# A change to a kernel

A Trainium2 kernel in Tile. Each change is traced through the code before it is run; then its result is given, and at the end why.

## The inputs

From the reference program:

~~~python
D_MODEL = 1024
BATCH = 1
SEQ = 256
DEPTH = 2
CHUNK = 64
GLA_HEADS = 4
GLA_DK = 64
GLA_DV = 128
GLA_RANK = 16
GLA_TAU = 16.0
RET_HEADS = 4
RET_DK = 128
RET_DV = 128
ROPE_BASE = 10000.0
D_FF = 2816
N_EXPERTS = 8
TOP_K = 2
D_FF_EXPERT = 1408
EPS = 1e-6
GLA_QK = GLA_HEADS * GLA_DK
GLA_V = GLA_HEADS * GLA_DV
RET_QK = RET_HEADS * RET_DK
RET_V = RET_HEADS * RET_DV
MIX_WIDTH = GLA_V + RET_V
IN_SPLITS = (GLA_QK, GLA_QK, GLA_V, GLA_V, GLA_RANK, RET_QK, RET_QK, RET_V, RET_V)
IN_WIDTH = sum(IN_SPLITS)
N_DENSE = (DEPTH + 1) // 2
N_MOE = DEPTH // 2
F32 = jnp.float32
CTX_LEN = 256
GRID_W = 64
MLA_HEADS = 8
QK_NOPE_DIM = 64
QK_ROPE_DIM = 32
QK_HEAD_DIM = QK_NOPE_DIM + QK_ROPE_DIM
V_HEAD_DIM = 64
Q_LORA_RANK = 256
KV_LORA_RANK = 128
MLA_OUT = MLA_HEADS * V_HEAD_DIM
CONV_DIM = 512
CONV_K = 3
D_IN = Q_LORA_RANK + KV_LORA_RANK + QK_ROPE_DIM + 3 * CONV_DIM
KV_COL_START = Q_LORA_RANK
KV_COL_END = Q_LORA_RANK + KV_LORA_RANK + QK_ROPE_DIM
N_MOD = 9
def setup_inputs(seed=0):
    out = dict(first_inputs(seed))
    for name, value in second_inputs(seed + 1).items():
        if name != "x":
            out[name + "_2"] = value
    return out
def setup_inputs(seed=0):
    import zlib
    import numpy as np
    out = dict(_drawn_inputs(seed))
    spreads = {}
    factors = {'norm_mix_g': 3.209,
     'norm_ffn_g': 2.944,
     'gla_b_alpha': 4.683,
     'gla_norm_g': 8.0,
     'ret_gn_g': 4.386,
     'ret_gn_b': 4.281,
     'ctx_2': 3.833,
     'b_ada_2': 3.21,
     'q_norm_w_2': 8.0,
     'kv_norm_w_2': 8.0}
    for name, (base, spread) in spreads.items():
        noise = np.random.default_rng([zlib.crc32(name.encode()), seed]).standard_normal(out[name].shape)
        drawn = base * np.exp(spread * noise) if base else spread * noise
        out[name] = __import__('jax').numpy.asarray(drawn.astype(out[name].dtype))
    for name, factor in factors.items():
        out[name] = (out[name] * factor).astype(out[name].dtype)
    return out
~~~

## The kernel

This version passes the check below. Parts that the changes do not touch are left out, as marked.

~~~python
import math
from collections import deque
import numpy as np
import concourse.bacc as bacc
import concourse.bass as bass
import concourse.tile as tile
from concourse import mybir
from concourse.bass_utils import run_bass_kernel_spmd
F32 = mybir.dt.float32
F32R = mybir.dt.float32r
I32 = mybir.dt.int32
BF16 = mybir.dt.bfloat16
AF = mybir.ActivationFunctionType
ALU = mybir.AluOpType
AX = mybir.AxisListType
P = 128
D = 1024
EPS = 1e-6
MARGIN = 0.2
TUNE = {
    "a0": (3, 4, 0), "b0": (3, 1.5, 1), "a1": (3, 1.5, 1), "moe": (-100, -1, 1, (0.5, 7)), "c0": (1, 2.5, 0), "d0": (1, 0.5, 0),
    "e0": (1, 4, 1), "c1": (2, 0, 0), "d1": (1, 1.5, 0), "e1": (3, 0, 0),
}
BFP = [True, True]
SEG = [8, 8]
PLAN = [(1, 0, 5), (1, 1, 5), (1, 1, 4), (2, 0, 7), (2, 1, 3)]
NEXP = 8
ATT_SCALE = 1.0 / math.sqrt(96)
INS = [
    "x", "c", "positions", "ada_w", "ada_b", "norm_mix_g", "norm_ffn_g", "w_in", "gla_w_alpha",
    "gla_b_alpha", "gla_norm_g", "ret_gn_g", "ret_gn_b", "w_out", "ffn_w1", "ffn_w3", "ffn_w2",
    "router_w", "moe_w1", "moe_w3", "moe_w2", "final_g", "c_2", "ctx_2", "c_ctx_2", "w_ada_2",
    "b_ada_2", "norm_w_2", "w_ffn1_in_2", "w_ffn1_out_2", "w_ffn2_in_2", "w_ffn2_out_2", "w_in_2",
    "q_norm_w_2", "kv_norm_w_2", "w_uq_2", "w_ukv_2", "conv_w_2", "w_out_2", "final_norm_w_2",
]
ROWS = [
    ("ada_b", 96), ("norm_mix_g", 16), ("norm_ffn_g", 16),
    ("b_ada_2", 144), ("norm_w_2", 48), ("c", 8), ("c_2", 8), ("c_ctx_2", 8), ("gla_norm_g", 8),
    ("ret_gn_g", 8), ("ret_gn_b", 8), ("final_g", 8), ("q_norm_w_2", 4), ("kv_norm_w_2", 2),
    ("conv_w_2", 24), ("final_norm_w_2", 8),
]
ROW0 = {}
_n = 0
for _name, _k in ROWS:
    ROW0[_name] = _n
    _n += _k
NROWS = _n
C_ID, C_SGN, C_INVF, C_CS = 0, 128, 129, 130
CP_W = 130 + 256
B_D, B_CUM128, B_CUM64, B_SUF64, B_SUF128 = 0, 1024, 1152, 1280, 1344
B_STRICT, B_IOTA, B_LT, B_MASK = 1472, 1600, 1728, 1792
CB_W = 1920
# ... lines 53 to 69 left out
    same = (s // 64) == (tt // 64)
# ... lines 71 to 87 left out
    def __getattr__(self, n):
        return self
    def __call__(self, *a, **k):
        return self
    def __getitem__(self, i):
        return self
    def __enter__(self):
        return self
    def __exit__(self, *a):
        return False
    def __gt__(self, o):
        return self
class Timed:
    SETS = {"Silu": "silu", "Exp": "ln", "Ln": "ln", "Sin": "sin"}
    def __init__(self, nc):
        self.real = nc
        self.pe = self.dve = self.act = self.dma = 0.0
        self.q = {"sync": 0.0, "gpsimd": 0.0, "scalar": 0.0}
        self.table = None
        self.cells = {}
        self.tensor, self.vector, self.scalar, self.gpsimd, self.sync = (
            self._Engine(self, e) for e in ("tensor", "vector", "scalar", "gpsimd", "sync"))
    def __getattr__(self, n):
        return getattr(self.real, n)
    def save(self):
        return (self.pe, self.dve, self.act, self.dma, dict(self.q), self.table, {k: list(v) for k, v in self.cells.items()})
    def load(self, s):
        self.pe, self.dve, self.act, self.dma, self.q, self.table, self.cells = s
    def span(self, ap):
        if not hasattr(ap, "tensor") or str(ap.space) not in ("SB", bass.MemoryType.PSUM):
            return ()
        dims = ap.ap
        lo = ap.offset % dims[0][0]
        hi = lo + sum(st * (n - 1) for st, n in list(dims)[1:])
        tag = ap.tensor.tag
        get = self.cells.setdefault
        return [get((tag, i), [0.0, None, 0.0]) for i in range(lo // 128, hi // 128 + 1)]
    def ready(self, ap):
        return max([c[0] for c in self.span(ap)], default=0.0)
    def run(self, eng, t, cost, outs, ins, tail=0.0):
# ... lines 128 to 131 left out
        for c in co:
            t = max(t, c[0] + (0.0 if c[1] == eng else 0.15), c[2] + 0.15 if eng != "pe" else c[2] + 0.1)
        e = t + cost
        for c in ci:
# ... lines 136 to 139 left out
    class _Engine:
        def __init__(self, top, name):
            self.top, self.name, self.eng = top, name, getattr(top.real, name)
        def __getattr__(self, n):
# ... lines 144 to 147 left out
            def g(*a, **k):
# ... lines 149 to 171 left out
                if name == "tensor":
                    r = n == "matmul" and a[1].dtype == F32R
                    cost = 0.0025 + size / 2400 if r else 0.03 + size / 2400 if a[1].dtype == BF16 else max(0.22, size / 600) if n == "matmul" else 0.11
                    top.pe = top.run("pe", top.pe, cost, [o], ins)
                elif name == "vector":
                    if n == "tensor_reduce":
                        size = max(size, 512)
                    top.dve = top.run("dve", top.dve, (0.13 if n == "scalar_tensor_tensor" else 0.07) + 1.04e-3 * size, [o], ins)
                elif name == "scalar":
                    fn = (a[2] if len(a) > 2 else k.get("func"))
# ... lines 182 to 189 left out
class Stream:
    R = 3
    N = 4
    def __init__(self, plan=None):
        self.dry = plan is None
        self.plan = [] if plan is None else plan
        self.g = 0
    def bind(self, nc, raw, whi, wlo, tensors):
# ... lines 198 to 206 left out
        self.pieces = None
        self.look = 1.5
        self.ahead = 1
        self.upto = 3
        self.until = 0.0
        self.width = 256
    def rawview(self, j):
        name, idx, r0, nb, c0, n, kind = self.plan[j]
        s = self.rslot[j]
        return self.raw[:, s * 2048:s * 2048 + nb * n].rearrange("p (k n) -> p k n", k=nb)
    def dma(self, j):
        name, idx, r0, nb, c0, n, kind = self.plan[j]
        w = self.t[name]
        for i in idx:
            w = w[i]
        src = w[r0:r0 + nb * P, c0:c0 + n].rearrange("(k p) n -> p k n", p=P)
        self.nc.sync.dma_start(self.rawview(j), src)
    def slot(self, s):
        o = (s % self.N) * 2048
        return self.whi[:, o:o + 2048], self.wlo[:, o:o + 2048]
    def split(self, j):
        nc = self.nc
        name, idx, r0, nb, c0, n, kind = self.plan[j]
        raw = self.rawview(j)
        hi, lo = self.slot(j)
        def two(dst, src):
            h, l = dst(hi), dst(lo)
            nc.scalar.activation(h, src, AF.Copy)
            nc.vector.tensor_tensor(out=l, in0=src, in1=h.bitcast(F32), op=ALU.subtract)
# ... lines 236 to 293 left out
    def use(self, j):
        name, idx, r0, nb, c0, n, kind = self.plan[j]
        return nb * n / 128 * 3 * self.width / 2400
    def need(self, j):
        return self.until + sum(self.use(i) for i in range(self.g, j))
    def lend(self, on):
        if self.dry or on == self.lent:
            return
        self.lent = on
        if not on:
            self.free.append(self.R)
        elif self.R in self.free:
            self.free.remove(self.R)
            self.last_busy = False
        else:
            self.last_busy = True
    def get(self, *key):
# ... lines 311 to 316 left out
        self.pump(must=j)
        self.until = max(self.until, self.nc.pe) + self.use(j)
        nb, n, kind = key[3], key[5], key[6]
        assert self.split_i > j, key
# ... lines 321 to 324 left out
    def done(self, h):
        if self.dry:
            return
        self.freed[h[2]] = True
        self.pump()
class Kern:
    def __init__(self, nc, tc, t, stream, pool, psum, raw, dump=None):
        self.nc, self.tc, self.t, self.S, self.pool, self.raw = nc, tc, t, stream, pool, raw
        self.dumpf = dump
        self.held = set()
        self.ada_bank = True
        self.steps = deque()
# ... lines 337 to 339 left out
        self.banks = [psum.tile([P, 512], F32, name=f"bank{i}") for i in range(8)]
# ... lines 341 to 343 left out
    def dump(self, name, ap):
        if self.dumpf is not None:
            self.dumpf(self.nc, name, ap)
    def pb(self, hold=False):
        for _ in range(8):
            i = self.bi
            self.bi = (self.bi + 1) % 8
            if i not in self.held and (i < 7 or not self.ada_bank):
                break
        else:
            raise AssertionError("no free bank")
        if hold:
            self.held.add(i)
        b = self.banks[i]
        return (b, i) if hold else b
    def T_(self, tag, n, dt=F32):
        return self.pool.tile([P, n], dt, tag=tag, name=tag)
    def mm3(self, out, a, b, start, stop):
        mm = self.nc.tensor.matmul
        mm(out, a[0], b[0], start=start, stop=False, skip_group_check=True)
        mm(out, a[0], b[1], start=False, stop=False, skip_group_check=True)
        mm(out, a[1], b[0], start=False, stop=stop, skip_group_check=True)
    def mm(self, out, a, b, start=True, stop=True):
        self.nc.tensor.matmul(out, a, b, start=start, stop=stop, skip_group_check=True)
    def tr(self, out, in_):
        self.nc.tensor.transpose(out, in_, self.ident)
    def col(self, name, i):
        return self.cols[:, ROW0[name] + i:ROW0[name] + i + 1]
    def stt(self, out, in0, scalar, in1, op0, op1):
        self.nc.vector.scalar_tensor_tensor(out=out, in0=in0, scalar=scalar, in1=in1, op0=op0, op1=op1)
    def tt(self, out, a, b, op):
        self.nc.vector.tensor_tensor(out=out, in0=a, in1=b, op=op)
    def hilo(self, hi, lo, src):
        self.nc.scalar.activation(hi, src, AF.Copy)
        self.tt(lo, src, hi.bitcast(F32), ALU.subtract)
    def act(self, out, in_, f, **k):
        self.nc.scalar.activation(out, in_, f, **k)
    def rsqrt_from(self, out, ps, scale):
        self.act(out, ps, AF.Ln, scale=scale, bias=self.eps)
        self.act(out, out, AF.Exp, scale=-0.5)
    def lnset(self):
        self.nc.scalar.preload_act_table_set("natural_log_exp_and_others")
    def ada_init(self, early):
        self.ada_vecs = [(1, l, v) for l in range(2) for v in range(6)] + [(2, l, v) for l in range(2) for v in range(9)]
        first, rest = self.ada_vecs[:2], self.ada_vecs[2:]
        self.ada_chunks = [(vec, hc, ch) for hc in range(2) for ch in range(4) for vec in (first[1], first[0])]
        self.ada_chunks += [(vec, hc, ch) for vec in rest for hc in range(2) for ch in range(4)]
        self.ada_view = early + [self.raw[:, Stream.R * 2048 + i * 1024:Stream.R * 2048 + (i + 1) * 1024] for i in range(2)]
        self.ada_slot = [None] * len(self.ada_chunks)
        self.ring0 = len(early)
        self.ada_free = deque(range(len(self.ada_view)))
        self.ring_on = True
        self.ada_i = 0
        self.ada_d = 0
        self.ada_hold = self.ada_upto(2, 0, 1)
        self.ada_pend = []
        self.starting = True
        self.rowt = self.T_("S2", 512)
        self.ada_acc, self.ada_row = [], None
        self.ada_bf = self.ada_stage = None
        self.ada_kk = 0
        self.ada_k = 0
        self.credit = self.rate = 0.0
        self.limit = 0
        self.left, self.segs = 1e9, []
        self.nmod = 0
        self.ada_dma()
    def ada_done(self, i):
        if i >= 16 or self.ada_slot[i] >= self.ring0 or self.ada_d < 16:
            self.ada_free.append(self.ada_slot[i])
            if not self.ring_on:
                self.ring(False)
    def ring(self, on):
        self.ring_on = on
        if on:
            self.S.lend(True)
        elif all(i in self.ada_free for i in (self.ring0, self.ring0 + 1)):
            self.S.lend(False)
            self.S.pump(False)
    def ada_more(self, tag):
        a = self.T_(tag, 2048)
        self.ada_free.extend(range(len(self.ada_view), len(self.ada_view) + 2))
        self.ada_view += [a[:, 0:1024], a[:, 1024:2048]]
        self.ada_dma()
    def ada_less(self):
        n = self.ring0 + 2
        assert len(self.ada_free) == len(self.ada_view) - self.ring0
        del self.ada_view[n:]
        self.ada_free = deque(i for i in self.ada_free if i < n)
    def ada_tile(self, tag):
        t = self.T_(tag, 2048)
        self.accs = [t[:, i * 512:(i + 1) * 512] for i in range(4)]
    def ada_dma(self):
        while self.ada_d < self.ada_hold:
            i = self.ada_d
            sl = next((sl for sl in self.ada_free if i < 16 or sl >= self.ring0 + 2 or self.ring_on and (self.S.dry or self.S.lent and not self.S.last_busy)), None)
            if sl is None:
                return
# ... lines 442 to 444 left out
            w = self.t["ada_w" if b == 1 else "w_ada_2"][l]
            c0 = v * 1024 + hc * 512
            src = w[ch * 256:(ch + 1) * 256, c0:c0 + 512].rearrange("(k p) n -> p k n", p=P)
            eng = self.nc.sync if i < 16 else self.nc.gpsimd
            eng.dma_start(self.ada_view[sl].rearrange("p (k n) -> p k n", k=2), src)
            self.ada_d += 1
    def ada_conds(self, b, l, v):
        if b == 1:
            return ["c"]
        return ["c_2", "c_ctx_2"] if (l == 0 or v < 5) else ["c_2"]
    def ada_first(self):
        i = self.ada_i
# ... lines 457 to 468 left out
        if ch == 3:
            row = self.Tt[0:1, 0:512]
            self.act(row, self.row0[0][0:1, :], AF.Copy)
            self.held.discard(self.row0[1])
            self.ada_pend.append((vec, hc, 0, None, row, None))
    def ada_step(self, pe=False):
        i = self.ada_i
        while self.ada_i == i:
            self.ada_sub(pe)
    def ada_sub(self, pe=False):
        i = self.ada_i
        if self.ada_chunks[i][0] == (1, 0, 0):
# ... lines 481 to 485 left out
        if ch == 0 and kk == 0:
            if len(self.ada_pend) + len(conds) > 4:
                self.ada_reduce()
            self.ada_acc = [None] * len(conds)
            self.ada_row = None
        self.ada_dma()
        assert self.ada_d > i
        w = self.ada_view[self.ada_slot[i]].rearrange("p (k n) -> p k n", k=2)
        m = len(conds)
        if pe:
            one = self.ada_row is None
            if one:
                self.ada_row = self.pb(hold=True)
            o = self.sidx[conds[0]] + ch * 2
            for kk in range(kk, 2):
                self.mm(self.ada_row[0][0:m, :], self.silu[:, o + kk:o + kk + 8 * m - 7:8], w[:, kk, :], one and kk == 0, ch == 3 and kk == 1)
        else:
            for ci, cn in enumerate(conds):
# ... lines 504 to 517 left out
        self.ada_kk = 0
        self.ada_done(i)
        self.ada_i += 1
        self.ada_dma()
        if ch == 3:
            row = None
            if self.ada_row is not None:
                if any(p[4] is not None for p in self.ada_pend):
                    self.ada_reduce()
                row = self.rowt[0:m, :]
                self.act(row, self.ada_row[0][0:m, :], AF.Copy)
                self.held.discard(self.ada_row[1])
                self.ada_row = None
            parts = [None] * m
            if self.ada_bf is not None and row is None:
                if any(p[5] is not None for p in self.ada_pend):
                    self.ada_reduce()
                parts = [[self.ada_bf[:, (ci * 3 + w) * 512:(ci * 3 + w + 1) * 512] for w in range(3)] for ci in range(m)]
            for ci, a in enumerate(self.ada_acc):
                self.ada_pend.append((vec, hc, ci, a, row, parts[ci]))
            if parts[0] is not None:
                self.ada_stage = self.ada_split(list(zip(self.ada_acc, parts)))
                next(self.ada_stage)
        elif self.ada_stage is not None:
            self.ada_stage = next(self.ada_stage, None) and self.ada_stage
    def ada_parts(self, on):
        self.ada_bf = None
        if on:
            self.ada_bf = self.T_("A1", 4096, BF16)
            self.ada_one = self.ada_bf[:, 3072:3073]
            self.act(self.ada_one, self.ones[:, 0:1], AF.Copy)
    def ada_split(self, accs):
        for a, p in accs:
            self.act(p[0], a, AF.Copy)
        yield 1
        for a, p in accs:
            self.tt(a, a, p[0], ALU.subtract)
            self.act(p[1], a, AF.Copy)
        yield 1
        for a, p in accs:
            self.tt(p[2], a, p[1], ALU.subtract)
    def ada_ready(self):
        if self.ada_stage is not None:
            return 1e9
        return max(self.nc.ready(a) for p in self.ada_pend for a in ([p[3]] if p[5] is None else p[5]) + [p[4]] if a is not None)
    def ada_reduce(self):
        pend = self.ada_pend
        while self.ada_stage is not None:
            self.ada_stage = next(self.ada_stage, None) and self.ada_stage
        for n, (vec, hc, ci, acc, row, parts) in enumerate(pend):
            for j in range(4):
                o = self.banks[7][:, n * 4 + j:n * 4 + j + 1]
                if parts is not None:
                    for w in range(3):
                        self.mm(o, parts[w][:, j * P:(j + 1) * P], self.ada_one, w == 0, w == 2)
# ... lines 573 to 595 left out
        self.ada_pend = []
    def ada_upto(self, b, l, v):
        if (b, l, v) == (1, 0, 0):
            return 16
        return (self.ada_vecs.index((b, l, v)) + 1) * 8
    def tick(self, n=1.0, fill=True):
        self.outc += 1
        while self.steps and self.steps[0][0] <= self.outc:
            self.steps.popleft()[1]()
        self.credit += self.rate * n
        self.left -= n
        if self.left <= 0:
            self.ada_seg()
        if fill:
            self.fill()
    def ada_plan(self, *segs):
        self.segs = list(segs)
        self.left = 0.0
        self.ada_seg()
    def ada_seg(self):
        if not self.segs:
            return
        weight, vec = self.segs.pop(0)
        self.limit = self.ada_upto(*vec)
        self.credit = 0.0
        self.rate = max(0, self.limit - self.ada_i) / weight
        self.left = weight
    def fill(self):
        nc = self.nc
        self.S.pump()
        if self.S.dry or self.starting:
            return
        if self.ada_pend and nc.pe > self.ada_ready() + MARGIN:
            self.ada_reduce()
        while self.ada_i < self.ada_hold:
            self.ada_dma()
            i = self.ada_i
            if self.ada_d <= i:
                break
            there = nc.ready(self.ada_view[self.ada_slot[i]])
            at0 = self.ada_chunks[i][2] == 0 and self.ada_kk == 0
            pure = at0 or self.ada_row is not None
            pe = pure and self.pelook is not None and there < nc.pe and nc.dve > nc.pe + self.pelook and (self.ada_row is not None or len(self.held) < self.maxheld)
            if not pe and (self.ada_row is not None and not at0 or max(nc.pe, nc.dve) < there or (self.credit < 1.0 or i >= self.limit) and nc.dve > nc.pe + self.look):
                break
            if at0 and len(self.ada_pend) + len(self.ada_conds(*self.ada_chunks[i][0])) > 4:
                break
            self.credit -= 1.0 if pe else 0.5
            self.ada_sub(pe)
    def ada_need(self, b, l, v):
        n = self.ada_upto(b, l, v)
        while self.ada_i < n:
            ch = self.ada_chunks[self.ada_i][2]
            self.ada_step(self.ada_row is not None if ch else self.pelook is not None and self.nc.dve > self.nc.pe)
        if any(p[0] <= (b, l, v) for p in self.ada_pend):
            self.ada_reduce()
    def mod(self, b, l, v, ci, d):
        if (b, l, v, ci, d // 4) not in self.mods:
            self.ada_need(b, l, v)
        return self.mods[(b, l, v, ci)][:, d:d + 1]
    def norm(self, half, x):
        K = self
        class Norm:
            n = m = 0
            bank = None
            def add(self, d):
                if self.bank is None:
                    self.bank = K.pb(hold=True)
                while len(K.sqq) >= 4:
                    K.sq_flush()
                o = (K.sqn % 4) * 256
                K.sqn += 1
                K.act(K.Tt[:, o:o + 256], x[:, d, :], AF.Square)
                K.sqq.append((self, K.Tt[:, o:o + 256]))
            def finish(self):
                while self.m < 8:
                    K.sq_flush()
                r = K.Tt[:, 1024 + half * 256:1280 + half * 256]
                K.rsqrt_from(r, self.bank[0][:, 0:256], 1.0 / D)
                K.held.discard(self.bank[1])
                return r
        return Norm()
    def sq_flush(self):
        n, sq = self.sqq.popleft()
        self.mm(n.bank[0][:, 0:256], self.ones, sq, n.m == 0, n.m == 7)
        n.m += 1
    def modulate_steps(self, x, r, A, B, hi, lo, k0=0, k1=8):
        t = [self.Tt[:, 1536:1792], self.Tt[:, 1792:2048]]
        for k in range(k0, k1 + 1):
            if k < k1:
                self.stt(t[k % 2], x[:, k, :], A(k), r, ALU.mult, ALU.mult)
                self.act(hi(k), t[k % 2], AF.Identity, bias=B(k))
            if k > k0:
                j = k - 1
                self.stt(lo(j), t[j % 2], B(j), hi(j).bitcast(F32), ALU.add, ALU.subtract)
            yield
    def modulate(self, *a):
        for _ in self.modulate_steps(*a):
            pass
    def proj(self, outs, order, hT, kouter=False, mid=None, prek=None):
        hi, lo = hT
        def rhs(w, grp, k):
            return w[:, :, k, :] if len(grp) == 2 else w[:, grp[0], k, :]
        def po(b, m, grp):
            v = b[0:m].rearrange("p (a n) -> p a n", a=2)
            return v if len(grp) == 2 else v[:, grp[0], :]
        if kouter:
            held = [self.pb(hold=True) for _ in outs]
            banks = [b for b, _ in held]
            for h in order:
                for k in range(8):
# ... lines 707 to 712 left out
                    if h == order[0] and mid is not None:
                        mid(k)
            for (fk, m, halves, cb), (b, i) in zip(outs, held):
                self.held.discard(i)
                cb(b)
                self.tick()
# ... lines 719 to 728 left out
    def fk(self, w, f):
        return lambda k: (w[0][:, k, f * P:(f + 1) * P], w[1][:, k, f * P:(f + 1) * P])
    def ffn(self, n1, i1, o1, n3, i3, o3, n2, i2, hT, halves, order, xs, gate, norms, mid=None, nxt=None):
        S = self.S
        joint = len(halves) == 2
        W = 512 if joint else 256
# ... lines 735 to 738 left out
        U = self.T_("U", 1536)
        hv = [t.rearrange("p (f w n) -> p f w n", f=2, w=2) for t in hid]
        def H(i, first):
            c1 = S.get(n1, i1, 0, 8, o1 + i * 256, 256, "n")
            c3 = S.get(n3, i3, 0, 8, o3 + i * 256, 256, "n")
            res = {}
            def cb(f, w):
                def g(b):
                    res[(f, w)] = b
                    if w == 0:
                        s = U[:, ((i * 2 + f) % 3) * 512:((i * 2 + f) % 3) * 512 + 512]
                        self.act(s[:, 0:W], b[:, h0 * 256:h0 * 256 + W], AF.Silu)
                        res[f] = s[:, 0:W]
                    else:
                        s = res[f]
                        self.tt(s, s, b[:, h0 * 256:h0 * 256 + W], ALU.mult)
                        v = hv[i % 3]
                        self.hilo(v[:, f, 0, 0:W], v[:, f, 1, 0:W], s)
                return g
            outs = [(self.fk(c, f), P, halves, cb(f, w)) for f in range(2) for w, c in ((0, c1), (1, c3))]
            self.proj(outs, order, hT, kouter=first, mid=mid)
            S.done(c1)
            S.done(c3)
        def Y(pairs, last):
# ... lines 763 to 778 left out
            def fin(b, grp, d):
                for h in grp:
                    self.stt(xs[h][:, d, :], b[:, h * 256:h * 256 + 256], gate(h, d), xs[h][:, d, :], ALU.mult, ALU.add)
                    if last and norms[h] is not None:
                        norms[h].add(d)
                self.tick(0.5 / len(groups), False)
# ... lines 785 to 809 left out
        def Y1(pairs, last):
# ... lines 811 to 828 left out
            if last:
                for b in yb:
                    self.held.discard(b[1])
            for c in cs:
                S.done(c)
# ... lines 834 to 841 left out
    def setup(self):
# ... lines 843 to 890 left out
        for i in range(3):
            self.ada_step()
        sqs = self.T_("xc", 2048).rearrange("p (d n) -> p d n", d=8)
        for dq in range(4):
# ... lines 895 to 915 left out
        self.S.pump(most=0, must=0)
        self.ada_reduce()
        self.rows = rows
    def setup2(self):
# ... lines 920 to 932 left out
        MAGIC = 12582912.0
        ts(n, ang, 1.0 / (2 * math.pi), MAGIC, ALU.mult, ALU.add)
        nc.vector.tensor_scalar(out=n, in0=n, scalar1=MAGIC, scalar2=None, op0=ALU.subtract)
        c1 = 6.28125
# ... lines 937 to 954 left out
    def small_rms(self, sq_src, ps_scale, out):
        b = self.pb()
        n = len(sq_src)
        for i, s in enumerate(sq_src):
            self.mm(b, self.ones, s, start=i == 0, stop=i == n - 1)
        self.rsqrt_from(out, b, ps_scale)
    def mixer1(self, l, hT, x, nrm, prek=None):
        nc, S, t = self.nc, self.S, self.t
# ... lines 963 to 968 left out
        U = self.T_("U", 1536)
        xc = self.T_("xc", 2048)
        cb = self.hB
        T = self.Tt
# ... lines 973 to 991 left out
        c0, c1 = chunk(0), chunk(256)
        def cp_(dst, sc):
            return lambda b: act(dst, b[:, 0:256], AF.Copy, scale=sc)
# ... lines 995 to 1002 left out
        def gla_z():
            b = self.pb()
            for s in range(2):
                mm(b[:, s * 256:(s + 1) * 256], ga[:, s * P:(s + 1) * P], wal)
            e = T[:, 1536:2048]
            act(e, b, AF.Abs)
            act(e, e, AF.Exp, scale=-1.0)
            act(e, e, AF.Ln, bias=1.0)
            stt(la, b, 0.0, e, ALU.min, ALU.subtract)
# ... lines 1012 to 1025 left out
        def gla_prod():
            tt(qf, gq, eb, ALU.mult)
            tt(kf, gk, enb, ALU.mult)
            tt(qb, gq, enb, ALU.mult)
            tt(kb, gk, eb, ALU.mult)
            g4 = gk.rearrange("p (f s n) -> p f s n", f=2, s=2)
            tt(kS.rearrange("p (f s n) -> p f s n", f=2, s=2), g4[:, :, :, 0:64], es64.rearrange("p (f s n) -> p f s n", f=2, s=2), ALU.mult)
            tt(v2(qt), v2(gq)[:, :, 128:256], v2(ec128), ALU.mult)
            tt(v2(kt), v2(gk)[:, :, 0:128], v2(es128), ALU.mult)
# ... lines 1035 to 1055 left out
        def gla_off():
            bs = [self.pb(), self.pb()]
            dst = S0[:, :, 128:256].rearrange("p (f i) n -> p f i n", i=2)
            for i in range(2):
                pr = slice(i * 64, i * 64 + 64)
                for f in range(2):
                    mm(bs[i][:, f * P:(f + 1) * P], v2(kt)[pr, f, :], v2(qt)[pr, f, :])
                act(dst[:, :, i], bs[i][:, 0:256].rearrange("p (f n) -> p f n", f=2), AF.Copy)
        def pv(v, f):
            b = self.pb()
            for i in range(2):
                h = f * 2 + i
                mm(b[:, i * 256:(i + 1) * 256], v[:, 0, h * P:(h + 1) * P], S0[:, h, :], True, False)
                mm(b[:, i * 256 + 128:(i + 1) * 256], v[:, 1, h * P:(h + 1) * P], S1[:, h, :], False, True)
            return b
        sqb = [T[:, 512:1024], T[:, 0:512]]
        rb = T[:, 1536:2048]
        def gla_pv(f):
            b = pv(gv, f)
            act(ngla[:, f * 2:f * 2 + 2, :], v2(b), AF.Copy)
            act(sqb[f], b, AF.Square)
        def gla_norm():
            bs = [self.pb(), self.pb()]
            for f in range(2):
                mm(bs[f], self.ones, sqb[f])
            for f in range(2):
                act(sqb[f], bs[f], AF.Ln, scale=1.0 / P, bias=self.eps)
            for f in range(2):
                act(sqb[f], sqb[f], AF.Exp, scale=-0.5)
            for h in range(4):
                stt(ngla[:, h, :], ngla[:, h, :], self.col("gla_norm_g", l * 4 + h), v2(sqb[h // 2])[:, h % 2, :], ALU.mult, ALU.mult)
        def rope(dst, h):
            def g(b):
                t1 = T[:, 1536 + (h % 2) * 256:1792 + (h % 2) * 256]
                t2 = T[:, 2048 + (h % 2) * 256:2304 + (h % 2) * 256]
                tt(t1, b[:, 0:256], self.cosT, ALU.mult)
                tt(t2[0:64], b[64:128, 0:256], self.sinT[64:128], ALU.mult)
                tt(t2[64:128], b[0:64, 0:256], self.sinT[0:64], ALU.mult)
                tt(dst[:, h, :], t1, t2, ALU.add)
            return g
        Dm = v4(cb[:, B_D:B_D + 1024])
        def ret_scores(f):
            b = self.pb()
            for i in range(2):
                h = f * 2 + i
                mm(b[:, i * 256:(i + 1) * 256], rk[:, h, 0:128], rq[:, h, :])
            tt(S0[:, f * 2:f * 2 + 2, :], v2(b), Dm[:, f * 2:f * 2 + 2, :], ALU.mult)
        def ret_scores1():
            b = self.pb()
            for h in range(4):
                mm(b[:, h * P:(h + 1) * P], rk[:, h, 128:256], rq[:, h, 128:256])
            tt(S1, v4(b), Dm[:, :, 0:128], ALU.mult)
        nret = v4(xc[:, 0:1024])
        def ret_pv(f):
            act(xc[:, f * 512:f * 512 + 512], pv(rv, f), AF.Copy)
        def ret_mean(f):
            o = xc[:, f * 512:f * 512 + 512]
            m = self.pb()
            mm(m, self.ones, o)
            stt(o, m, -1.0 / P, o, ALU.mult, ALU.add)
            act(sqb[f], o, AF.Square)
        def ret_var(f):
            self.small_rms([sqb[f]], 1.0 / P, rb)
            for i in range(2):
                h = f * 2 + i
                stt(nret[:, h, :], nret[:, h, :], self.col("ret_gn_g", l * 4 + h), v2(rb)[:, i, :], ALU.mult, ALU.mult)
        def jobA(c0, cbs):
            for j in range(len(cbs) // 2):
                c = chunk(c0 + j * 256)
                self.proj([(self.fk(c, f), P, (0,), cbs[j * 2 + f]) for f in range(2)], (0,), hT)
                S.done(c)
        def jobB(c0, dst):
            for j in range(2):
                c = chunk(c0 + j * 256)
# ... lines 1130 to 1141 left out
        def gate_g(h):
            return lambda b: act(gsil[:, h, :], b[:, 0:256], AF.Silu)
        def gla_gate(f):
            if f == 0:
                ost[0] = self.T_("hid0", 2048, F32R).rearrange("p (h w n) -> p h w n", h=4, w=2)
            for h in range(f * 2, f * 2 + 2):
                tt(gsil[:, h, :], gsil[:, h, :], ngla[:, h, :], ALU.mult)
                self.hilo(ost[0][:, h, 0, :], ost[0][:, h, 1, :], gsil[:, h, :])
        def gate_r(h):
            def g(b):
                if h == 0:
                    ost[1] = self.T_("hid1", 2048, F32R).rearrange("p (h w n) -> p h w n", h=4, w=2)
                s = T[:, 2048 + (h % 2) * 256:2304 + (h % 2) * 256]
                act(s, b[:, 0:256], AF.Silu)
                stt(s, nret[:, h, :], self.col("ret_gn_b", l * 4 + h), s, ALU.add, ALU.mult)
                self.hilo(ost[1][:, h, 0, :], ost[1][:, h, 1, :], s)
            return g
# ... lines 1159 to 1201 left out
    def moe(self, l, x, r, nrm, ctx_load, ctx_tr, ctx_h):
        nc, S, t = self.nc, self.S, self.t
        act, tt, stt, mm = self.act, self.tt, self.stt, self.mm
        cb = self.hB
        T = self.Tt
# ... lines 1207 to 1224 left out
        PB = self.T_("U", 3072, BF16)
# ... lines 1226 to 1232 left out
        A, B = lambda k: self.mod(1, l, 4, 0, k), lambda k: self.mod(1, l, 3, 0, k)
# ... lines 1234 to 1274 left out
        def los(n):
            for _ in range(n):
                b, s, q = tb.pop(0)
                o = slice(q * 512, (q + 1) * 512)
                tt(htok[:, s, 1, o], b[0], htok[:, s, 0, o].bitcast(F32), ALU.subtract)
                self.held.discard(b[1])
# ... lines 1281 to 1321 left out
        def gates():
            b = self.pb()
            for e in range(8):
                for s in range(2):
                    mm(b[:, e * 3:e * 3 + 3], Pb[:, s, e, :], gtb[:, s, e, :], s == 0, s == 1)
            nc.vector.tensor_reduce(out=gs, in_=b[:, 0:24].rearrange("p (e w) -> p e w", w=3), axis=AX.X, op=ALU.add)
        X = self.T_("hid0", 2048)
# ... lines 1329 to 1376 left out
        S.width = 128
        def gather(pr):
            for k2 in range(4):
                b = self.pb()
                for j in range(2):
                    k = k2 * 2 + j
                    for s in range(2):
                        for w in range(2):
                            mm(b[:, j * 256:(j + 1) * 256], htok[:, s, w, k * P:(k + 1) * P], Pm[:, s, pr * 2:pr * 2 + 2, :].rearrange("p e n -> p (e n)"),
                               s == 0 and w == 0, s == 1 and w == 1)
                self.hilo(Xhi[:, k2 * 2:k2 * 2 + 2, :], Xlo[:, k2 * 2:k2 * 2 + 2, :], b.rearrange("p (j n) -> p j n", j=2))
# ... lines 1388 to 1390 left out
        U = self.T_("U", 1536, F32R).rearrange("p (b w n) -> p b w n", b=3, w=2)
        S2 = self.T_("S2", 512)
# ... lines 1393 to 1409 left out
        def Tr(e, i):
            s = stmp[i % 2]
            b = self.pb()
            n = nfs(i) * P
            for f in range(nfs(i)):
                self.tr(b[:, f * P:(f + 1) * P], s[:, f * P:(f + 1) * P])
            self.hilo(U[:, i % 3, 0, 0:n], U[:, i % 3, 1, 0:n], b[:, 0:n])
# ... lines 1417 to 1429 left out
        def scatter(e, last=False):
            for d2 in range(4):
                b = self.pb()
                for j in range(2):
                    d = d2 * 2 + j
                    for w in range(2):
                        mm(b[:, j * 256:(j + 1) * 256], Yt[:, w, d * P:(d + 1) * P], Sm[:, e, :], w == 0, w == 1)
                for j in range(2):
                    d = d2 * 2 + j
                    stt(x[:, d, :], b[:, j * 256:(j + 1) * 256], self.mod(1, l, 5, 0, d), x[:, d, :], ALU.mult, ALU.add)
                    if last:
                        nrm.add(d)
# ... lines 1442 to 1461 left out
        for b in yb:
            self.held.discard(b[1])
        scatter(7, True)
    def mixer2(self, l, last, hT, order, xs, norms, mid=None, nxt=None):
        nc, S = self.nc, self.S
        act, tt, stt, mm = self.act, self.tt, self.stt, self.mm
        T = self.Tt
        U = self.T_("U", 1536)
        both = (0, 1)
        hv = (0,) if last else (0, 1)
        NW = 256 * len(hv)
        S.width = NW
# ... lines 1474 to 1487 left out
        def rope_pe(dst, b):
            t1, t2 = U[64:96, 0:256], U[64:96, 256:512]
            tt(t1, b[64:96, 0:256], cs64, ALU.mult)
            tt(t2, b[96:128, 0:256], sn96, ALU.mult)
            tt(dst, t1, t2, ALU.add)
        kpe = self.T_("S2", 512)[64:96, :]
        def cb_kv(b):
            act(cks, b, AF.Copy)
            act(sqk, b, AF.Square)
        def cb_kpe(b):
            kpeb[0] = b
        def cb_cq(i):
            def g(b):
                act(cqs[:, i, 0:NW], b[:, 0:NW], AF.Copy)
                act(u2[:, i, 0:NW], b[:, 0:NW], AF.Square)
            return g
# ... lines 1504 to 1527 left out
        def cb_gc(j):
            def g(b):
                if j == 0:
                    prep()
                act(u2[:, j % 2, 0:NW], b[:, 0:NW], AF.Copy)
            return g
        def cb_xv(j):
            def g(b):
                u = u2[:, j % 2, 0:NW]
                tt(u, u, b[:, 0:NW], ALU.mult)
            return g
        def cb_gb(j):
            def g(b):
                u = u2[:, j % 2, 0:NW].rearrange("p (a n) -> p a n", n=256)
                y = y1[:, 0:NW].rearrange("p (a n) -> p a n", n=256)
                nc.vector.tensor_scalar(out=y, in0=u, scalar1=cw(1, j), scalar2=None, op0=ALU.mult)
                stt(y[:, :, 1:256], u[:, :, 0:255], cw(0, j), y[:, :, 1:256], ALU.mult, ALU.add)
                stt(y[:, :, 0:255], u[:, :, 1:256], cw(2, j), y[:, :, 0:255], ALU.mult, ALU.add)
                tt(y1[:, 0:NW], y1[:, 0:NW], b[:, 0:NW], ALU.mult)
                self.hilo(convT[j // 2][:, j % 2, 0, 0:NW], convT[j // 2][:, j % 2, 1, 0:NW], y1[:, 0:NW])
            return g
        for jp in range(2):
            for c0, cbf in ((928, cb_gc), (1440, cb_xv), (416, cb_gb)):
                c = S.get("w_in_2", (l,), 0, 8, c0 + jp * 256, 256, "n")
                self.proj([(self.fk(c, f), P, hv, cbf(jp * 2 + f)) for f in range(2)], order, hT)
                S.done(c)
# ... lines 1554 to 1603 left out
        def s1b(i):
            h, hf = units[i]
            nk = 512 if hf == 0 else 256
            sm = stat(i)
            nc.vector.reciprocal(out=sm[:, 4:6], in_=sm[:, 2:4])
            for s in range(2):
                p = pbuf[i % 3][:, s, 0:nk]
                nc.vector.tensor_scalar(out=p, in0=p, scalar1=sm[:, 4 + s:5 + s], scalar2=None, op0=ALU.mult)
        def s2(i):
            h, hf = units[i]
            n = 4 if hf == 0 else 2
            for s in range(2):
# ... lines 1616 to 1619 left out
                dst = pT[i % 2][:, 0:n, s * P:(s + 1) * P]
                if s == 0 or hf == 1:
                    act(dst, src, AF.Copy)
                else:
                    nc.vector.tensor_copy(dst, src)
        def s3(i):
# ... lines 1626 to 1634 left out
            if h % 2 == 1:
                self.held.discard(state["b"][1])
                blk = h // 2
                a = attT[blk // 2]
# ... lines 1639 to 1649 left out
        ops = [attT[0], attT[0], attT[1], attT[1], convT[0], convT[0], convT[1], convT[1]]
        cs = {i: S.get("w_out_2", (l,), i * 256, 2, 0, 1024, "n") for i in (2, 3, 0, 1)}
        order = (0,) if last else order
        for gi, h in enumerate(order):
            bs = [self.pb(hold=True) for _ in range(4)]
            a0 = h * 256
            for n_, i in enumerate((2, 3, 0, 1)):
                c = cs[i]
                for d in range(8):
                    b = bs[d // 2][0]
                    out = b[:, (d % 2) * 256:(d % 2) * 256 + 256]
                    for kk in range(2):
                        k = i * 2 + kk
                        o = ops[k]
                        self.mm3(out, (c[0][:, kk, d * P:(d + 1) * P], c[1][:, kk, d * P:(d + 1) * P]),
                                 (o[:, k % 2, 0, a0:a0 + 256], o[:, k % 2, 1, a0:a0 + 256]), n_ == 0 and kk == 0 and d % 2 == 0, n_ == 3 and kk == 1)
                    if n_ == 3 and d % 2 == 1:
                        for dd in (d - 1, d):
                            stt(xs[h][:, dd, :], b[:, (dd % 2) * 256:(dd % 2) * 256 + 256], self.mod(2, l, 5, h, dd), xs[h][:, dd, :], ALU.mult, ALU.add)
                            norms[h].add(dd)
                    elif gi == 1 and n_ < 3 and nxt is not None:
                        nxt(1)
                if gi == len(order) - 1:
                    S.done(c)
            for b in bs:
                self.held.discard(b[1])
    def phase(self, name):
        self.look, self.S.look, self.S.ahead = TUNE[name][:3]
        self.pelook, self.maxheld = TUNE[name][3] if len(TUNE[name]) > 3 else (None, 0)
        self.log.append((f"{name}:{getattr(self, 'ada_i', 0)}", self.nc.pe))
    def views(self, b):
        if b == 1:
            a = self.T_("hA", 4096, F32R).rearrange("p (w k n) -> p w k n", w=2, k=8)
            return a[:, 0:1], a[:, 1:2]
        return tuple(self.T_(tag, 4096, F32R).rearrange("p (a k n) -> p a k n", a=2, k=8) for tag in ("hA", "hB"))
    def run(self, out):
        nc, S, t = self.nc, self.S, self.t
        early = [self.T_(tag, 2048) for tag in ("A1",)] + [self.T_("U", 1536)]
        early = [early[0][:, 0:1024], early[0][:, 1024:2048], early[1][:, 0:1024]]
        self.hB = self.T_("hB", 4096)
        early += [self.hB[:, i * 1024:(i + 1) * 1024] for i in range(4)]
        self.phase("a0")
        self.ada_init(early)
        self.ada_tile("A0")
        self.setup()
        xl = self.xl
        xs = {0: xl}
        nx = {}
        def ctx_load():
            st = self.hB
            nx["st"] = [st[:, i * 1024:(i + 1) * 1024] for i in range(2)]
            for i in range(2):
                nc.scalar.dma_start(nx["st"][i], t["ctx_2"][0][i * P:(i + 1) * P, :])
        def ctx_tr():
            xc = xs[1] = self.T_("xc", 2048).rearrange("p (d n) -> p d n", d=8)
            for dq in range(4):
                b = self.pb()
                for j in range(2):
                    for i in range(2):
                        self.tr(b[:, j * 256 + i * 128:j * 256 + i * 128 + 128], nx["st"][i][:, (dq * 2 + j) * P:(dq * 2 + j + 1) * P])
                self.act(xc[:, dq * 2:dq * 2 + 2, :], b.rearrange("p (a n) -> p a n", a=2), AF.Copy)
        def begin(l, v):
            nx["h"] = self.views(2)
            nx["lv"] = (l, v)
        def half_steps(h):
            l, v = nx["lv"]
            hT = nx["h"]
            r = norms[h].finish()
            yield
            yield from self.modulate_steps(xs[h], r, lambda k: self.mod(2, l, v + 1, h, k), lambda k: self.mod(2, l, v, h, k),
                                           lambda k: hT[0][:, h, k, :], lambda k: hT[1][:, h, k, :])
        def half(h):
            for _ in half_steps(h):
                pass
# ... lines 1724 to 1738 left out
        for l in range(2):
# ... lines 1740 to 1743 left out
            def mods(k0, k1):
                self.modulate(xl, r, lambda k: self.mod(1, l, 1, 0, k), lambda k: self.mod(1, l, 0, 0, k),
                              lambda k: hT[0][:, 0, k, :], lambda k: hT[1][:, 0, k, :], k0, k1)
            if l == 0:
# ... lines 1748 to 1750 left out
                for _ in range(5):
                    self.ada_step()
                def prek(k):
                    if k in (1, 2):
                        for _ in range(3 - k):
                            self.ada_step()
                    if k == 4:
                        while self.ada_i < 16:
                            self.ada_step()
                        self.starting = False
                        S.upto = 1 << 30
                        S.pump(False)
                        nc.gpsimd.dma_start(self.hB[:, 0:CB_W], t["cb"])
# ... lines 1764 to 1773 left out
            self.dump(f"x_mix{l}", xl)
            self.phase(["b0", "moe"][l])
            r = norms[0].finish()
            norms[0] = self.norm(0, xl)
# ... lines 1778 to 1784 left out
            else:
                self.ada_need(1, 1, 5)
                assert self.ada_i >= self.ada_upto(1, 1, 5)
                self.ring(False)
                self.moe(l, xl, r, norms[0], ctx_load, ctx_tr, ctx_h)
            self.dump(f"x_ffn{l}", xl)
        def between():
            r = norms[0].finish()
            norms[0] = self.norm(0, xl)
            for d in range(8):
                self.stt(xl[:, d, :], xl[:, d, :], self.col("final_g", d), r, ALU.mult, ALU.mult)
                norms[0].add(d)
        self.ada_tile("A0")
        self.ring(True)
        self.ada_hold = self.ada_upto(*PLAN[3])
        order = (1, 0)
        for l in range(2):
            last = l == 1
            order2 = (0,) if last else order
            def nxt(v, l_=None):
                def g(n):
                    if "g" not in st:
                        st["w"] = st.get("w", 0) + 1
                        if st["w"] < 2:
                            return
                        begin(l if l_ is None else l_, v)
                        st["g"] = half_steps(order[0])
                    for _ in range(n):
                        next(st["g"], None)
                st = {}
                return g
            self.phase(f"c{l}")
            if l == 0:
                self.ada_parts(BFP[0])
                self.ada_plan((SEG[0], (2, 0, 2)), (58 - SEG[0], PLAN[3]))
            else:
                self.ada_plan((58, (2, 1, 8)))
            def mid(k):
                if l == 0 and k == 1:
                    between()
                if k == (7 if l == 0 else 1):
                    half(0)
                    norms.update({0: self.norm(0, xl), 1: self.norm(1, xs[1])})
            self.ffn("w_ffn1_in_2", (l,), 0, "w_ffn1_in_2", (l,), 2816, "w_ffn1_out_2", (l,), nx["h"], (0, 1), order, xs,
                     lambda h, d: self.mod(2, l, 2, h, d), norms, mid=mid, nxt=nxt(3))
            self.dump(f"x2_f1{l}", xl)
            self.dump(f"c2_f1{l}", xs[1])
            self.ada_need(*PLAN[3] if l == 0 else (2, 1, 8))
            assert not self.ada_pend
            self.ada_parts(False)
            def mid(k):
                if k == 1:
                    half(0)
                    norms.update({0: self.norm(0, xl), 1: self.norm(1, xs[1])})
            self.phase(f"d{l}")
            self.mixer2(l, last, nx["h"], order, xs, norms, mid=mid, nxt=None if last else nxt(6))
            self.dump(f"x2_m{l}", xl)
            self.dump(f"c2_m{l}", xs[1])
            if l == 0:
                self.ada_tile("A0")
                self.ada_hold = len(self.ada_chunks)
                self.ada_parts(BFP[1])
                self.ada_plan(*([(SEG[1], (2, 0, 8))] if PLAN[3] != (2, 0, 8) else []), (62 - SEG[1], PLAN[4]))
            self.phase(f"e{l}")
            if last:
                begin(l, 6)
                half(0)
                norms[0] = self.norm(0, xl)
                mid = None
            self.ffn("w_ffn2_in_2", (l,), 0, "w_ffn2_in_2", (l,), 2816, "w_ffn2_out_2", (l,), nx["h"], (0,) if last else (0, 1),
                     order2, xs, lambda h, d: self.mod(2, l, 8, h, d), norms, mid=mid, nxt=None if last else nxt(0, 1))
            self.dump(f"x2_f2{l}", xl)
        self.log.append(("end", self.nc.pe))
        r = norms[0].finish()
        yo = self.T_("hid0", 2048).rearrange("p (d n) -> p d n", d=8)
        ot = self.T_("hid1", 2048).rearrange("p (s n) -> p s n", s=2)
        for d in range(8):
# ... lines 1862 to 1872 left out
def emit(tc, t, out, dump=None):
# ... lines 1874 to 1878 left out
    S = Stream(plan.plan)
    with tc.manual_schedule(), tc.tile_pool(name="sb", bufs=1) as pool, tc.tile_pool(name="ps", bufs=1, space=bass.MemoryType.PSUM) as psum:
        raw = pool.tile([P, (Stream.R + 1) * 2048], F32, tag="raw", name="raw")
        whi = pool.tile([P, Stream.N * 2048], F32R, tag="whi", name="whi")
        wlo = pool.tile([P, Stream.N * 2048], F32R, tag="wlo", name="wlo")
# ... lines 1884 to 1888 left out
def kernel(**inputs):
# ... lines 1890 to 1895 left out
    for key, a in arrays.items():
        t[key[3:]] = nc.dram_tensor(key, a.shape, mybir.dt.from_np(a.dtype), kind="ExternalInput").ap()
    out = nc.dram_tensor("out", (1, 256, 1024), F32, kind="ExternalOutput").ap()
# ... lines 1899 to 1903 left out
~~~

## The check

Each version is built for the chip and then run in the instruction-level simulator with its race detector on. The run must end, and the outputs must be finite and agree with the reference within bounds. A version can fail by a data race, a semaphore race, a deadlock, NaN or inf, wrong values, a read of memory that it has not written, or a refusal by the build. The simulator fills memory that was never written with NaN and refuses most reads of bytes that still belong to an earlier tile. Tile gives a tile its slot at its first write; tiles of one tag take their slots in the order in which the code first writes them, while other ready work may be reordered; a deadlock over slots is found when the kernel is built. The race detector takes semaphore waits and drains, with what follows from them, as order. Queue order serves between TensorE's matmuls and transposes, except in the row-tile case below; on another engine it does not order a compute instruction's write after an earlier compute instruction's read, whatever the distance. It also counts as data races, when nothing orders them, two engines on one PSUM bank and 32-partition quadrant, reads included; two matmuls from different row tiles of one tiling mode into one bank and quadrant; and two Pool instructions in which different Q7 cores both read or both write the same 16 partitions, the cores being counted from each operand's start partition. A wait on an engine's compute instruction covers its earlier compute instructions. Most reads of SBUF or PSUM bytes last written under another tensor's name are refused, padding included.

## Change 1, to the kernel above

~~~diff
--- before.py
+++ after.py
@@ -18,8 +18,9 @@
 EPS = 1e-6
 MARGIN = 0.2
 TUNE = {
-    "a0": (3, 4, 0), "b0": (3, 1.5, 1), "a1": (3, 1.5, 1), "moe": (-100, -1, 1, (0.5, 7)), "c0": (1, 2.5, 0), "d0": (1, 0.5, 0),
-    "e0": (1, 4, 1), "c1": (2, 0, 0), "d1": (1, 1.5, 0), "e1": (3, 0, 0),
+    "a0": (3, 4, 0, None, 0, None), "b0": (3, 1.5, 1, None, 0, None), "a1": (3, 1.5, 1, None, 0, None),
+    "moe": (-100, -1, 1, 0.5, 0, (2, 0, 1)), "c0": (1, 2.5, 0, 2, 0, (2, 0, 2)), "d0": (1, 0.5, 0, None, 0, None),
+    "e0": (1, 4, 1, None, 0, None), "c1": (2, 0, 0, None, 0, None), "d1": (1, 1.5, 0, None, 0, None), "e1": (3, 0, 0, None, 0, None),
 }
 BFP = [True, True]
 SEG = [8, 8]
@@ -542,6 +543,7 @@
             self.ada_stage = next(self.ada_stage, None) and self.ada_stage
     def ada_parts(self, on):
         self.ada_bf = None
+        self.rowt = self.T_("S2", 512)
         if on:
             self.ada_bf = self.T_("A1", 4096, BF16)
             self.ada_one = self.ada_bf[:, 3072:3073]
@@ -635,13 +637,17 @@
             there = nc.ready(self.ada_view[self.ada_slot[i]])
             at0 = self.ada_chunks[i][2] == 0 and self.ada_kk == 0
             pure = at0 or self.ada_row is not None
-            pe = pure and self.pelook is not None and there < nc.pe and nc.dve > nc.pe + self.pelook and (self.ada_row is not None or len(self.held) < self.maxheld)
+            pe = pure and self.pelook is not None and there < nc.pe and nc.dve > nc.pe + self.pelook and (self.ada_row is not None or len(self.held) < 7 and i < self.peupto)
             if not pe and (self.ada_row is not None and not at0 or max(nc.pe, nc.dve) < there or (self.credit < 1.0 or i >= self.limit) and nc.dve > nc.pe + self.look):
                 break
             if at0 and len(self.ada_pend) + len(self.ada_conds(*self.ada_chunks[i][0])) > 4:
                 break
-            self.credit -= 1.0 if pe else 0.5
-            self.ada_sub(pe)
+            if self.fine:
+                self.credit -= 1.0 if pe else 0.5
+                self.ada_sub(pe)
+            else:
+                self.credit -= 1.0
+                self.ada_step(pe)
     def ada_need(self, b, l, v):
         n = self.ada_upto(b, l, v)
         while self.ada_i < n:
@@ -1674,8 +1680,8 @@
             for b in bs:
                 self.held.discard(b[1])
     def phase(self, name):
-        self.look, self.S.look, self.S.ahead = TUNE[name][:3]
-        self.pelook, self.maxheld = TUNE[name][3] if len(TUNE[name]) > 3 else (None, 0)
+        self.look, self.S.look, self.S.ahead, self.pelook, self.fine, upto = TUNE[name]
+        self.peupto = self.ada_upto(*upto) if upto is not None else 1 << 30
         self.log.append((f"{name}:{getattr(self, 'ada_i', 0)}", self.nc.pe))
     def views(self, b):
         if b == 1:
@@ -1688,8 +1694,8 @@
         early = [early[0][:, 0:1024], early[0][:, 1024:2048], early[1][:, 0:1024]]
         self.hB = self.T_("hB", 4096)
         early += [self.hB[:, i * 1024:(i + 1) * 1024] for i in range(4)]
+        self.ada_init(early)
         self.phase("a0")
-        self.ada_init(early)
         self.ada_tile("A0")
         self.setup()
         xl = self.xl
@@ -1831,7 +1837,7 @@
             self.dump(f"c2_f1{l}", xs[1])
             self.ada_need(*PLAN[3] if l == 0 else (2, 1, 8))
             assert not self.ada_pend
-            self.ada_parts(False)
+            self.ada_bf = None
             def mid(k):
                 if k == 1:
                     half(0)
~~~

### Trace

1. The hunks, in order.
- `TUNE`: six fields per phase. `moe` keeps `pelook` 0.5 and gains `upto` (2,0,1). `c0` gains `pelook` 2 and `upto` (2,0,2). `fine` is 0 everywhere.
- `ada_parts`: adds `self.rowt = self.T_("S2", 512)`, a new tile of tag `S2` (bufs 1, 2 KiB per partition).
- `fill`: `maxheld` becomes the constant 7 plus `i < self.peupto`, and `ada_step(pe)` replaces `ada_sub(pe)`. This touches banks 0 to 6, `ada_row` and `credit`.
- `phase`: unpacks six fields and calls `ada_upto`.
- `run`: `ada_init` now precedes `phase("a0")`.
- `run`: `ada_parts(False)` becomes `self.ada_bf = None`.

2. Python-level checks.
- Every `TUNE` entry has six fields, and `maxheld` had its only printed use in the replaced line.
- `ada_vecs` holds 12 entries of block 1, then block 2. Index (2,0,1) is 13, so `peupto` = 112 in `moe`, equal to the initial `ada_hold`. Index (2,0,2) is 14, so `peupto` = 120 in `c0`.
- Does `ada_init` need anything from `phase`? It calls `ada_dma`, whose printed lines use `ada_free`, `ring_on` and `S.lent`, and none of `look`, `pelook` or `ahead`. Lines 442 to 444 are left out.

3. Whole chunks in `fill`.
- `ada_step` loops `while self.ada_i == i: self.ada_sub(pe)`.
- On the PE path one call runs `for kk in range(kk, 2)` and reaches `self.ada_i += 1`, so the sequence matches the old call.
- On the Vector path the two halves of a chunk (lines 504 to 517, left out) now go out back to back. `ada_need` and `setup` use the same form.
- `fill` tests `if self.ada_d <= i: break` before the step, so `assert self.ada_d > i` holds. `ada_kk` is 0 at every entry.
- The arithmetic is the same. Only the emission points move, and Tile draws the waits from the accesses.

4. The PE path in `c0`, chunks 112 to 119, vector (2,0,2), `conds` = `c_2`, `c_ctx_2`, m = 2.
- Chunk 112 (hc 0, ch 0): `at0` is true, and `ada_row = self.pb(hold=True)`. kk 0 has start true, kk 1 has start false. The output is `[0:2, :]`, 512 fp32, one bank.
- The stationary slice `o+kk : o+kk+9 : 8` gives 2 columns.
- Chunk 113: `ada_row is not None`, so the chunk either runs on PE or `fill` breaks on `self.ada_row is not None and not at0`. No Vector half enters the group.
- Chunk 115 (ch 3): stop at kk 1, then `act(row, ada_row[0][0:m, :], Copy)`, then the bank is discarded.
- Chunks 116 to 119 repeat this for hc 1.
- Can another start clear the bits of the open group? The Trainium skill, "PSUM — Partial Sum Buffer", states that a first matmul clears the written-bits of the whole bank on the quadrants it writes. The bank is in `held`, and `pb` tests `i not in self.held`, so no other group lands there.

5. Is `rowt` overwritten while a row is still pending? Chunk 119 reaches `if any(p[4] is not None for p in self.ada_pend): self.ada_reduce()` before the copy. The hc 0 row is therefore read first, and the write follows that read on one tile, which Tile orders. Partitions 0 and 1, all 512 columns, are written under the new name by that ScalarE copy before the row enters `ada_pend`. A PSUM source with an fp32 SBUF destination is legal for ScalarE.

6. Rows together with `ada_bf`, new in `c0`.
- With a row, `if self.ada_bf is not None and row is None` is false. `parts` stays `[None, None]`, `ada_acc` is `[None, None]`, and no `ada_split` starts.
- `ada_ready` filters with `if a is not None`, which leaves the row.
- If an earlier Vector half left `ada_stage` open, `ada_reduce` drains it in its `while` loop before any matmul.
- Entries with parts and entries with a row use separate columns `n*4 + j` of bank 7. Each parts group finishes w = 0 to 2 before the next start, so a later start clears bits but not data.
- The row branch of `ada_reduce` (lines 573 to 595) is left out.

7. The order of tag `S2`, one slot.
- The printed tiles are the `ada_init` `rowt`, the `S2` of `moe`, the `c0` `rowt`, `kpe` of layer 0, the `e0` `rowt`, and `kpe` of layer 1.
- `moe` has returned before `ada_parts(BFP[0])`, so all accesses of its `S2` precede the first write of the `c0` row in program order.
- Can that row live past the first write of `kpe`? After `ffn`, `ada_need(2,0,7)` runs to index 19, chunk 160, equal to `ada_hold`. It may use PE there, since `ada_need` ignores `peupto`. It ends on ch 3, reduces, and `assert not self.ada_pend` follows. All row reads precede `mixer2`.
- In `d0` `ada_i` equals `ada_hold`, so nothing is stepped.
- The `e0` `rowt` is never written: `pelook` is None in `e0` and `c1`, in both `fill` and `ada_need`. A tile gets its slot at its first write, so this one takes none and cannot block the layer 1 `kpe`.
- The last hunk keeps two further unused `S2` tiles from being declared and removes no instruction or wait.
- The tags that `ffn` takes in lines 735 to 738 are left out. Tag size stays 512 fp32, so SBUF does not grow.

8. Bank count in `c0`.
- While `ada_bank` is true, `pb` offers banks 0 to 6.
- At the first `H`, `kouter` holds 4 banks and `norms[0]` holds 1 from the last scatter. `between` releases that bank and takes one again. With a row the total is 6.
- After `half(0)` the norm bank is free, and later `H` calls rotate over 6 banks.
- In the last `Y`, two norm banks are held, and `fill` opens no row there once `i` reaches 120.
- A row opened through `gate(h, d)` or `nxt` takes the next bank in rotation, not the bank just handed out, as long as another is free.
- How many banks `Y` holds is in left-out lines, so neither `no free bank` nor a reuse of an unread bank can be shown.

9. The `moe` phase. The threshold 7 and `pelook` 0.5 give the same PE test as before, and `i < 112` adds nothing while `ada_hold` is 112. The moment of the last row copy relative to the first write of the `moe` `S2` depends on lines that are left out. `ctx_h` is left out, and no printed line places a row access after that write.

10. Weighing. No fault follows from the printed lines.
- The possible faults, in the order they would be met, are a bank assertion at build with the extra held row in `c0`, a slot cycle on `S2` in `moe`, and a bank reused before its read in `Y`. Each depends on lines that are left out.
- The riskiest new access is the ScalarE write of `rowt[0:2, :]` into the single `S2` slot between `moe` and `kpe`. It is closed by the fresh tile in `ada_parts` and by `assert not self.ada_pend` ahead of `mixer2`.
- The version is expected to pass.

Verdict before the run: it passes the check (chance of passing: 70 in 100).

### Result

The version passed the check.

## Why change 1 passed

A near version deadlocked:

~~~text
DeadlockException: Deadlock detected!
Tile S2_7828 (needed by I-7885, InstActivation from kernel.py::189) is waiting for a slot of tag 'S2' (without tag= or offset=, a tile's tag is its name) of pool 'sb' (bufs=1); all of that tag's slots are held by S2_77.
If the tiles on a line above must be live at the same time, raise bufs= for their tag or give some of them another tag.
  line 1904, in kernel: with tile.TileContext(nc) as tc:
~~~

From that version to this one:

~~~diff
--- before.py
+++ after.py
@@ -544,4 +544,5 @@
     def ada_parts(self, on):
         self.ada_bf = None
+        self.rowt = self.T_("S2", 512)
         if on:
             self.ada_bf = self.T_("A1", 4096, BF16)
@@ -1837,5 +1838,5 @@
             self.ada_need(*PLAN[3] if l == 0 else (2, 1, 8))
             assert not self.ada_pend
-            self.ada_parts(False)
+            self.ada_bf = None
             def mid(k):
                 if k == 1:
~~~

The weak place is the single slot of tag `S2` (pool `sb`, bufs 1). The change gives `c0` a `pelook` of 2, so `ada_sub` can take the PE path there and write `self.rowt[0:m, :]` after `moe` has run.

In the near version `rowt` is still the tile made in `ada_init`. Its accesses then extend into `c0`, and a tile is released only after all its accessors. Meanwhile `moe` takes `S2 = self.T_("S2", 512)`. The message says that `S2_7828` waits for a slot of tag `S2` and that `S2_77` holds it. `S2_77` is likely the `ada_init` `rowt`, and `S2_7828` the tile of `moe`. The `c0` row copy comes after `moe` in the code and runs on ScalarE, as does the activation that waits for the slot, so it does not run first and release `S2_77`; that closes the cycle.

The kernel before the change has the same lines. They were protected because only `moe` had a `pelook`, so no row was written after that phase.

The line that keeps it right is `self.rowt = self.T_("S2", 512)` in `ada_parts`. It gives `c0` its own tile, whose reads end at `assert not self.ada_pend`, before `kpe`. The second hunk only avoids declaring two unused tiles; its separate effect is not run.

The rule comes from the message, the check's text on slots and the kernel's `tc.manual_schedule()`: with one slot, the lifetimes of a tag's tiles must not interleave where `tc.manual_schedule()` keeps the old tile's last access behind the new tile's first write.

On a chip. No chip run of this version is shown, and a pass in the simulator leaves that open.

The trace in hindsight. The forecast was right. Step 7 decided it: it ordered the `S2` tiles and showed that the fresh `c0` `rowt` lives between the `S2` of `moe` and `kpe`. The numbers of steps 2 and 7 recount: indices 13, 14 and 19 give 112, 120 and 160. 

Steps 2, 3, 6, 7, 8 and 9 leaned on left-out lines (`ada_dma`, `ada_sub`, `ada_reduce`, `ffn`, `ctx_h`). The pass settles, for the built schedule, the doubts of step 10: no `no free bank` assertion, no `S2` cycle in `moe`, and no harmful bank reuse in `Y`. The trace did not follow what the old `rowt` would cause in `c0`; the near version shows the deadlock.

To carry over. When a change enables a code path in a later phase, list the tiles that the path writes, and check for each single-slot tag that no other tile of that tag is first written between the tile's first and new last access.
